# A change to a kernel

A Trainium2 kernel in Tile. Each change is traced through the code before it is run; then its result is given, and at the end why.

## The inputs

From the reference program:

~~~python
D_MODEL = 2048
BATCH = 1
SEQ = 256
DEPTH = 2
N_MIXERS = 2
N_RGLRU = (DEPTH + 1) // 2
N_RWKV = DEPTH // 2
D_FF = 4 * D_MODEL
D_RNN = D_MODEL
RG_HEADS = 8
RG_BLOCK = D_RNN // RG_HEADS
CONV_W = 4
RG_C = 8.0
RW_HEAD = 64
RW_HEADS = D_MODEL // RW_HEAD
DECAY_LORA = 96
AAA_LORA = 96
GATE_LORA = 256
RMS_EPS = 1e-6
GN_EPS = 64e-5
kernel_name = 'hybrid_rglru_rwkv7_sqrelu_trunk'
~~~

The reference program's inputs, by name, type and shape:

~~~text
x: float32 [1, 256, 2048]
norm_mix_g: float32 [2, 2048]
norm_mlp_g: float32 [2, 2048]
w_mlp_up: float32 [2, 2048, 8192]
w_mlp_down: float32 [2, 8192, 2048]
final_norm_g: float32 [2048]
rg_w_in: float32 [1, 2048, 4096]
rg_conv_w: float32 [1, 4, 2048]
rg_conv_b: float32 [1, 2048]
rg_gx_w: float32 [1, 8, 256, 256]
rg_gx_b: float32 [1, 2048]
rg_ga_w: float32 [1, 8, 256, 256]
rg_ga_b: float32 [1, 2048]
rg_lambda: float32 [1, 2048]
rg_w_out: float32 [1, 2048, 2048]
rw_mu: float32 [1, 6, 2048]
rw_w_rkv: float32 [1, 3, 2048, 2048]
rw_w0: float32 [1, 2048]
rw_w1: float32 [1, 2048, 96]
rw_w2: float32 [1, 96, 2048]
rw_a0: float32 [1, 2048]
rw_a1: float32 [1, 2048, 96]
rw_a2: float32 [1, 96, 2048]
rw_g1: float32 [1, 2048, 256]
rw_g2: float32 [1, 256, 2048]
rw_k_k: float32 [1, 2048]
rw_k_a: float32 [1, 2048]
rw_r_k: float32 [1, 32, 64]
rw_ln_g: float32 [1, 2048]
rw_ln_b: float32 [1, 2048]
rw_w_out: float32 [1, 2048, 2048]
~~~

## The kernel

This version passes the check below. Parts that the changes do not touch are left out, as marked.

~~~python
import math
from contextlib import ExitStack
import numpy as np
import concourse.bass as bass
import concourse.tile as tile
from concourse import mybir
from concourse._compat import with_exitstack
F32 = mybir.dt.float32
F32R = mybir.dt.float32r
AF = mybir.ActivationFunctionType
ALU = mybir.AluOpType
PSUM = bass.MemoryType.PSUM
P = 128
D = 2048
NF = D // P
NP = NF // 2
S = 256
T = 64
NCH = S // T
# ... lines 20 to 22 left out
KK_EPS2 = 1e-24
VECS = [
# ... lines 25 to 27 left out
    "w0", "a0", "k_k", "k_a", "r_k", "ln_g", "ln_b",
]
DERIVED = ["hgx", "hga", "c", "nc", "hw0", "ha0", "kah", "kam", "nkk", *(f"om{j}" for j in range(6))]
class Lanes:
    def __init__(self):
        self.lanes = {}
    def add(self, lane, gen):
        self.lanes.setdefault(lane, []).append(gen)
# ... lines 36 to 46 left out
            for lane in lanes or list(self.lanes):
                self.step(lane)
@with_exitstack
def trunk(ctx: ExitStack, tc: tile.TileContext, A: dict, out: bass.AP):
    nc = tc.nc
    act, dve, pe = nc.scalar.activation, nc.vector, nc.tensor
    def pool(name, side="right"):
        return tc.tile_pool(name=name, bufs=1, side=side, reuse_waits="tile")
    cp = ctx.enter_context(tc.tile_pool(name="cp", bufs=1))
    wp = ctx.enter_context(tc.tile_pool(name="wp", bufs=1))
    kp = ctx.enter_context(tc.tile_pool(name="kp", bufs=1))
    pp = ctx.enter_context(tc.tile_pool(name="pp", bufs=2, space=PSUM))
    dp = ctx.enter_context(tc.tile_pool(name="dp", bufs=1, space=bass.MemoryType.DRAM))
    def o_(name):
        return kp.tile([P, 2, 2 * S], F32R, tag="o", bufs=12, name=name)
    def x_(name, shape, dt=F32):
        return kp.tile(shape, dt, tag="x", bufs=8, name=name)
    def t_(name, shape=(P, 2, S), dt=F32):
        return kp.tile(list(shape), dt, tag="t", bufs=8, name=name)
    def w_(name, shape):
        return kp.tile(shape, F32, tag="w", bufs=2, name=name)
    def xm_(name):
# ... lines 69 to 82 stand in the diff
    Dv = cp.tile([P, len(DERIVED), NF], F32, name="Dv")
    def der(name, f=None):
        i = DERIVED.index(name)
        return Dv[:, i, :] if f is None else Dv[:, i, f : f + 1]
    def vall(name):
        return V[:, VECS.index(name), :]
    def derive():
        dve.tensor_scalar(der("hgx"), vall("gxb"), 0.5, None, op0=ALU.mult)
        dve.tensor_scalar(der("hga"), vall("gab"), 0.5, None, op0=ALU.mult)
        dve.tensor_scalar(der("hw0"), vall("w0"), 0.5, None, op0=ALU.mult)
        dve.tensor_scalar(der("ha0"), vall("a0"), 0.5, None, op0=ALU.mult)
        dve.tensor_scalar(der("kah"), vall("k_a"), 0.5, None, op0=ALU.mult)
        dve.tensor_scalar(der("kam"), vall("k_a"), -0.5, 1.0, op0=ALU.mult, op1=ALU.add)
        dve.tensor_scalar(der("nkk"), vall("k_k"), -0.5, None, op0=ALU.mult)
        i, j = VECS.index("mu0"), DERIVED.index("om0")
        dve.tensor_scalar(Dv[:, j : j + 6], V[:, i : i + 6], -1.0, 1.0, op0=ALU.mult, op1=ALU.add)
        yield
        lt = t_("lt", [P, 5, NF])
        lam = vall("lam")
        dve.scalar_tensor_tensor(lt[:, 0], lam, -1.0, lam, op0=ALU.mult, op1=ALU.max)
        act(lt[:, 1], lt[:, 0], AF.Exp, scale=-1.0)
        dve.tensor_scalar(lt[:, 2], lt[:, 1], 2.0, None, op0=ALU.add)
# ... lines 105 to 119 left out
    def split_x(hi, lo, src):
        nc.scalar.copy(out=hi, in_=src)
        dve.tensor_tensor(out=lo, in0=src, in1=hi.bitcast(F32), op=ALU.subtract)
    plan, ready = [], []
    AHEAD = 2
# ... lines 125 to 133 left out
    def ahead(m):
        while len(ready) < min(used[0] + m, len(plan)):
            n = len(ready)
            raw = wp.tile([P, 8 * P], F32, tag="raw", bufs=3, name=f"raw_{n}")
            hi, lo = (wp.tile([P, 8 * P], F32R, tag=m, bufs=AHEAD + 1, name=f"{m}_{n}") for m in ("hi", "lo"))
            nc.sync.dma_start(out=raw, in_=plan[n])
            split_x(hi, lo, raw)
            ready.append((hi, lo))
# ... lines 142 to 145 left out
    def mm3(ps, whi, wlo, xhl, start, stop, **kw):
        pe.matmul(ps, lhsT=whi, rhs=xhl[:, 0:S], start=start, stop=False, **kw)
        pe.matmul(ps, lhsT=whi, rhs=xhl[:, S : 2 * S], start=False, stop=False, **kw)
        pe.matmul(ps, lhsT=wlo, rhs=xhl[:, 0:S], start=False, stop=stop, **kw)
    def linear(pairs, ops, name, evict, rate=0.5, wide=False, mid=None, halves=()):
        n = len(ops)
        due = 0.0
        pairs = list(pairs)
        def between():
            nonlocal due
            due += rate
            while due >= 1.0:
                lanes.step()
                due -= 1.0
        def psum(p):
            if p in halves:
                return pp.tile([P, 2, 2, S], F32, tag="big", name=f"ps_{name}_{p}")
            return pp.tile([P, 2, S], F32, tag="lin", name=f"ps_{name}_{p}")
        def product(p, ps, j, hi, lo, i):
            o = slice(i % 8 * P, (i % 8 + 1) * P)
            if p in halves:
                pe.matmul(ps[:, j], lhsT=hi[:, o], rhs=ops[i], start=i == 0, stop=i == n - 1, skip_group_check=True)
                pe.matmul(
                    ps[:, j, 0], lhsT=lo[:, o], rhs=ops[i][:, 0:S], start=False, stop=i == n - 1, skip_group_check=True
# ... lines 170 to 175 stand in the diff
            for c in range(n // 8):
                chunks = [next_chunk() for _ in range(3)]
                for k in range(8):
                    for m, (hi, lo) in enumerate(chunks):
                        product(pairs[m // 2], tiles[pairs[m // 2]], m % 2, hi, lo, c * 8 + k)
                    if c:
                        between()
        for p in pairs:
            ps = tiles.get(p) or psum(p)
            at = (0, 1)
            if wide and p == pairs[0]:
                at = ()
            elif wide and p == pairs[1]:
                at = (1,)
            for c in range(n // 8):
# ... lines 191 to 197 stand in the diff
                    mid()
            evict(p, ps)
    def ops_of(tiles):
        return [t[:, j, :] for t in tiles for j in range(2)]
    hs0 = ExitStack()
    hp = hs0.enter_context(pool("h0"))
    h = [hp.tile([P, 4, S], F32, name=f"h_{q}") for q in range(4)]
    def hpair(p):
        return h[p // 2][:, 2 * (p % 2) : 2 * (p % 2) + 2, :]
    class SumSq:
        def __init__(self, name):
            self.name, self.n = name, 0
            self.acc = kp.tile([P, 2, S], F32, tag="acc", name=f"acc_{name}")
        def add(self, hp):
            if self.n == 0:
                act(self.acc, hp, AF.Square)
            else:
                self.sq = t_(f"sq_{self.name}_{self.n}")
                act(self.sq, hp, AF.Square)
                if self.n < NP - 1:
                    dve.tensor_tensor(out=self.acc, in0=self.acc, in1=self.sq, op=ALU.add)
            self.n += 1
        def parts(self):
            return [t[:, j, :] for t in (self.acc, self.sq) for j in range(2)]
        def mean(self):
            ps = pp.tile([P, S], F32, tag="sm", name=f"ms_{self.name}")
            for i, t in enumerate(self.parts()):
                pe.matmul(ps, lhsT=ones_d, rhs=t, start=i == 0, stop=i == 3)
            return ps
    def row_(name):
        return kp.tile([P, S], F32, tag="row", name=name)
    def rstd_cols(ss, name):
        ms = pp.tile([P, 2], F32, tag="sm", name=f"ms_{name}")
        for n, t in enumerate(ss.parts()):
            for i in range(2):
                pe.matmul(
                    ms[:, i : i + 1], lhsT=t[:, i * P : (i + 1) * P], rhs=ones_d[:, 0:1],
                    start=n + i == 0, stop=n == 3, skip_group_check=True,
                )
        r = cp.tile([P, 2], F32, name=f"rc_{name}")
# ... lines 238 to 240 left out
    def rstd_of(ss, name):
        r = rstd_cols(ss, name)
        ps = pp.tile([P, S], F32, tag="sm", name=f"spread_{name}")
        for i in range(2):
            pe.matmul(
                ps[:, i * P : (i + 1) * P], lhsT=r[:, i : i + 1].to_broadcast([P, P]), rhs=ident, start=True, stop=True
            )
        return ps
    def bc2(x):
        return x.unsqueeze(1).to_broadcast([P, 2, S])
    def scaled_op(o, gname, p):
        for j in range(2):
            f = 2 * p + j
            act(o[:, j, 0:S], hpair(p)[:, j, :], AF.Copy, scale=vec(gname, f))
            dve.scalar_tensor_tensor(
                o[:, j, S:], hpair(p)[:, j, :], vec(gname, f), o[:, j, 0:S].bitcast(F32),
# ... lines 257 to 275 left out
    class Mlp:
        def __init__(self, i):
            self.i, self.xt, self.ss = i, [], SumSq(f"mlp{i}")
        def feed(self, p):
            self.xt.append(x_(f"mx{self.i}_{p}", [P, 2, 2 * S], F32R))
            scaled_op(self.xt[-1], f"g_mlp{self.i}", p)
            self.ss.add(hpair(p))
        def run(self, done=None):
# ... lines 284 to 287 left out
            for q in range(4):
                at, most = [], range(NP - (q == 3))
                def up_out(p, ps):
                    s = t_(f"s_{i}_{p}")
                    nc.scalar.copy(out=s, in_=ps[:, :, 0])
                    dve.tensor_tensor(out=s, in0=s, in1=ps[:, :, 1], op=ALU.add)
                    dve.scalar_tensor_tensor(s, s, 0.0, s, op0=ALU.max, op1=ALU.mult)
                    at.append(o_(f"ao_{i}_{p}"))
                    split_x(at[-1][:, :, 0:S], at[-1][:, :, S:], s)
                def down_out(p, ps):
                    t = t_(f"t_{i}_{q}_{p}")
                    whole = ps
                    if p in most:
                        nc.scalar.copy(out=t, in_=ps[:, :, 0])
# ... lines 302 to 307 left out
                linear(range(8 * q, 8 * q + 8), ops_of(self.xt), f"up{i}", up_out, halves=range(4 * NP))
                linear(range(NP), ops_of(at), f"dn{i}_{q}", down_out, halves=most)
    rgs = ExitStack()
    tp = rgs.enter_context(pool("rg"))
    xt = [x_(f"rgx_{p}", [P, 2, 2 * S], F32R) for p in range(NP)]
# ... lines 313 to 318 left out
    nc.sync.dma_start(out=K128, in_=A["k128"])
# ... lines 320 to 323 left out
    def rg_norm():
# ... lines 325 to 328 left out
        nc.scalar.copy(out=r, in_=rstd_of(ss, "rg"))
        rstds.append(r)
# ... lines 331 to 333 left out
    def lru(hd, rp):
        raw = t_(f"graw_{hd}", [P, 8 * P])
        nc.sync.dma_start(out=raw, in_=A["gxa"][hd])
        rc = t_(f"rc_{hd}")
        for j in range(2):
            f = 2 * hd + j
            act(rc[:, j, :], rp[:, j, 4:], AF.Identity, bias=vec("cb", f), scale=vec("cw3", f))
            for k in range(3):
                dve.scalar_tensor_tensor(
                    rc[:, j, :], rp[:, j, k + 1 : k + 1 + S], vec(f"cw{k}", f), rc[:, j, :],
# ... lines 344 to 346 left out
        ro = t_(f"ro_{hd}", [P, 2, 2 * S], F32R)
        split_x(ro[:, :, 0:S], ro[:, :, S:], rc)
        yield
        hi, lo = (t_(f"{n}_{hd}", [P, 8 * P], F32R) for n in ("ghi", "glo"))
        split_x(hi, lo, raw)
        yield
        yield
        psx = pp.tile([P, 4, S], F32, tag="big", name=f"psx_{hd}")
        for m in (2, 3, 0, 1):
            for k in range(2):
                o = (m // 2) * 4 * P + k * 2 * P + (m % 2) * P
                mm3(psx[:, m, :], hi[:, o : o + P], lo[:, o : o + P], ro[:, k, :], k == 0, k == 1)
# ... lines 359 to 385 left out
    def rec_out(hd, ps):
# ... lines 387 to 390 left out
        rp = tp.tile([P, 2, S + 4], F32, tag="rp", bufs=2, name=f"rp_{hd}")
# ... lines 392 to 394 left out
    def gate_out(hd, ps):
        while hd >= 2 and hd - 2 not in finished:
            lanes.step("lru")
        g = xm_(f"gg_{hd}")
        dve.tensor_tensor(out=g, in0=ps, in1=bc2(rstds[0]), op=ALU.mult)
        act(g, g, AF.Gelu_apprx_tanh)
        gates[hd] = g
    for i, (kind, hd) in enumerate(rg_order):
        linear([hd], xops, kind, rec_out if kind == "rec" else gate_out, 1.5 if i == 0 else 1.1)
    lanes.drain()
    rgs.close()
    mlp = Mlp(0)
    def add_to_h(p, ps):
        for i in range(2):
            dve.tensor_tensor(out=hpair(p), in0=hpair(p), in1=ps[:, :, i], op=ALU.add)
    def rg_out(p, ps):
        add_to_h(p, ps)
        mlp.feed(p)
    linear(range(NP), ops_of(yt), "rgout", rg_out, halves=range(NP))
    hD = [dp.tile([P, 4, S], F32, name=f"hD_{q}") for q in range(4)]
    kD, rD, vD, tD = (
        [dp.tile([P, 2, S], F32, name=f"{n}_{p}") for p in range(NP)] for n in ("kD", "rD", "vD", "tD")
    )
    scD, zrD, bkD, vtD = [], [], [], []
    for hf in range(2):
# ... lines 420 to 429 stand in the diff
        if p == 0:
            nss.append(SumSq("rw"))
        if p == NP - 1:
            ahead(AHEAD + 1)
        nss[0].add(hpair(p))
        if p % 2 == 0:
            xn.append(x_(f"xn_{p // 2}", [P, 4, S]))
        for j in range(2):
            f = 2 * p + j
            act(xn[f // 4][:, f % 4, :], h[f // 4][:, f % 4, :], AF.Copy, scale=vec("g_mix1", f))
        if p % 2:
            nc.gpsimd.dma_start(out=hD[p // 2], in_=h[p // 2])
    mlp.run(norm_feed)
    rstd = rstd_of(nss[0], "rw")
    hs0.close()
    def normed(p):
        n = xn[p // 2][:, 2 * (p % 2) : 2 * (p % 2) + 2, :]
        dve.tensor_tensor(out=n, in0=n, in1=bc2(rstd), op=ALU.mult)
    def mix_pair(j, o, p):
        xm = xm_(f"xm_{j}_{p}")
        for i in range(2):
# ... lines 451 to 453 left out
            dve.scalar_tensor_tensor(
                xm[:, i, 1:], x[:, : S - 1], vec(f"mu{j}", f), xm[:, i, 1:], op0=ALU.mult, op1=ALU.add
            )
        split_x(o[:, :, 0:S], o[:, :, S:], xm)
    def mixer(j, name, ops):
        def make(p):
            ops.append(o_(f"{name}_{p}"))
            mix_pair(j, ops[-1], p)
# ... lines 462 to 470 left out
    for p in range(NP):
        normed(p)
        kops.append(o_(f"xk_{p}"))
        mix_pair(1, kops[p], p)
    def k_out(p, ps):
        ks = t_(f"ks0_{p}")
        nc.scalar.copy(out=ks, in_=ps)
        nc.gpsimd.dma_start(out=kD[p], in_=ks)
    def hidden(j, wd, first, tiles, name, tag, key):
        ps = pp.tile([P, tiles, S], F32, tag=tag, name=f"ps_{name}")
        kc = 8 // tiles
        def products(p, xo, hi, lo):
            for i in range(tiles):
                for k in range(2):
                    o = slice(((2 * p + k) % kc * tiles + i) * P, ((2 * p + k) % kc * tiles + i + 1) * P)
                    mm3(
                        ps[:, i, :], hi[:, o], lo[:, o], xo[:, k, :], p + k + i == 0, p + k == NP,
                        skip_group_check=True,
                    )
        late = None
        for p in range(NP):
            if 2 * p % kc == 0:
                raw = x_(f"raw_{name}_{p}", [P, 8 * P])
                nc.gpsimd.dma_start(out=raw, in_=wd[2 * p // kc])
            xo = t_(f"x{name}_{p}", [P, 2, 2 * S], F32R)
# ... lines 496 to 500 left out
            if 2 * p % kc == 0:
                hi, lo = (x_(f"{n}_{name}_{p}", [P, 8 * P], F32R) for n in ("hi", "lo"))
                split_x(hi, lo, raw)
                yield
            late = p, xo, hi, lo
# ... lines 506 to 508 left out
        if name == "w1":
            t = xm_("t_w1")[:, 0:1, :]
            act(t, src, AF.Tanh)
            src = t
        elif name == "g1":
            t = xm_("t_g1")
            act(t, src, AF.Tanh, scale=0.5)
            dve.tensor_scalar(t, t, 0.5, 0.5, op0=ALU.mult, op1=ALU.add)
            src = t
        if not first:
            hid[key] = kp.tile([P, 2, 2 * S], F32R, tag="hid", bufs=2, name=f"hid_{key}")
        o = hid[key][:, first : first + tiles]
        split_x(o[:, :, 0:S], o[:, :, S:], src)
    r_first, r_others = mixer(0, "xr", rops)
    lanes.add("a", hidden(3, A["wa1"][0], 0, 1, "w1", "sm", "wa"))
    lanes.add("a", hidden(4, A["wa1"][1], 1, 1, "a1", "sm", "wa"))
    lanes.add("a", r_first)
    def r_mid():
        lanes.drain("a")
        r_others()
    linear(range(NP), ops_of(kops), "k", k_out, 1.2, wide=True, mid=r_mid)
# ... lines 530 to 536 stand in the diff
        raw = x_(f"l2raw_{p}", [P, 4 * P])
        nc.sync.dma_start(out=raw, in_=A["lora2"][p])
        ks = pool_now.tile([P, 2, S], F32, tag="ks", bufs=2, name=f"ks_{p}")
        nc.sync.dma_start(out=ks, in_=kD[p])
        rs = pool_now.tile([P, 2, S], F32, tag="rs", bufs=2, name=f"rs_{p}")
        nc.gpsimd.dma_start(out=rs, in_=rD[p])
        loaded[p] = raw, ks, rs
    def prep_loads(up_to):
        asked[0] = max(asked[0], up_to)
        while len(loaded) <= min(asked[0], len(r_there) - 1):
            prep_load(len(loaded))
    def prep(p, j):
        hf, f, f8 = p // 4, 2 * p + j, (2 * p + j) % 8
        if j == 0:
            hl = t_(f"l2_{p}", [P, 2, 4 * P], F32R)
            while p not in loaded:
# ... lines 553 to 559 stand in the diff
                yield
# ... lines 561 to 568 stand in the diff
        pu = pp.tile([P, 2, S], F32, tag="sm", name=f"pu_{f}")
        for i in range(2):
            o = slice((2 * j + i) * P, (2 * j + i + 1) * P)
            mm3(pu[:, i, :], hl[:, 0, o], hl[:, 1, o], hid["wa"][:, i, :], True, True)
        thw = tp.tile([P, S], F32, tag="thw", bufs=2, name=f"thw_{f}")
        tha = tp.tile([P, S], F32, tag="tha", bufs=2, name=f"tha_{f}")
# ... lines 575 to 584 stand in the diff
        Pi = tp.tile([P, S], F32, tag="Pi", bufs=2, name=f"Pi_{f}")
        nc.gpsimd.memset(Pd[:, :, 0:1], 1.0)
        kk = tp.tile([P, S], F32, tag="kk", name=f"kk_{f}")
        act(kk, tha, AF.Identity, bias=der("nkk", f), scale=der("nkk", f))
        act(tha, tha, AF.Identity, bias=der("kam", f), scale=der("kah", f))
        act(Pi, thw, AF.Exp, scale=DECAY)
        act(Pd[:, :, 1:], v4(thw), AF.Exp, scale=-DECAY)
        act(PT[hf][:, f8, :], Pd[:, :, T], AF.Copy)
# ... lines 593 to 612 stand in the diff
            for e in range(2):
                pe.matmul(sc[:, e, c, :], lhsT=bk[parts(e), c, :], rhs=zs[parts(e), c, :], start=True, stop=True)
# ... lines 615 to 635 stand in the diff
        nc.scalar.copy(out=rs, in_=ps)
        nc.gpsimd.dma_start(out=rD[p], in_=rs)
        r_there.append(p)
        prep_loads(0)
        for j in range(2):
# ... lines 641 to 663 stand in the diff
        X = t_(f"X_{hf}", [P, 32, 32])
        nc.gpsimd.memset(X, 0.0)
        nc.gpsimd.memset(X.rearrange("p a b -> p (a b)")[:, 0::33], 1.0)
        for _ in range(6):
            yield
        AD = t_(f"AD_{hf}", [P, 32, 32])
        dve.transpose(AD, M.rearrange("p n t -> p t n"))
        yield
        dve.tensor_tensor(out=AD, in0=AD, in1=rN.unsqueeze(2).to_broadcast([P, 32, 32]), op=ALU.mult)
        yield
        tm = None
        for j in range(31):
            if tm is None or j % 2 == 0:
                tm = tm_tile(hf, j)
            a, b = 31 - j, j + 1
            tv = tm[:, j % 2, : a * b].rearrange("p (a b) -> p a b", b=b)
            dve.tensor_tensor(
                out=tv, in0=AD[:, j + 1 :, j : j + 1].to_broadcast([P, a, b]),
                in1=X[:, j : j + 1, : j + 1].to_broadcast([P, a, b]), op=ALU.mult,
            )
            dve.tensor_tensor(out=X[:, j + 1 :, : j + 1], in0=X[:, j + 1 :, : j + 1], in1=tv, op=ALU.add)
            yield
        Xs[hf] = X
    def tm_tile(hf, j):
        return kp.tile([P, 2, S], F32, tag="acc", name=f"tm_{hf}_{j}")
    def inverse(hf):
        while hf not in Xs:
            yield
        X, rho = Xs[hf], rhos[hf]
        A01 = t_(f"A01_{hf}", [P, 32, 32])
        load_blocks(hf, A01, 1)
        XT = w_(f"XT_{hf}", [P, 32, T])
        nc.gpsimd.memset(XT, 0.0)
        XD = t_(f"XD_{hf}", [P, 32, 32])
        dve.transpose(XD.rearrange("p n i -> p i n"), X)
        XR = t_(f"XR_{hf}", [P, 32, 32])
        dve.transpose(XR.rearrange("p n l -> p l n"), X.rearrange("p i l -> p l i"))
        yield
        for qd in range(4):
            q, d = slice(32 * qd, 32 * qd + 32), qd % 2
            nc.scalar.copy(out=XT[q, :, 32 * d : 32 * d + 32], in_=XD[q])
            if qd % 2:
                for _ in range(2):
                    yield
        dve.tensor_tensor(out=XD, in0=XD, in1=rho.unsqueeze(2).to_broadcast([P, 32, 32]), op=ALU.mult)
        G = t_(f"G_{hf}", [P, 32, 32])
        pq = pp.tile([P, 32, 32], F32, tag="big", name=f"pq_{hf}")
        px = pp.tile([P, 32, 32], F32, tag="big", name=f"px_{hf}")
        qs = [(slice(64 * bh, 64 * bh + 32), slice(64 * bh + 32, 64 * bh + 64)) for bh in range(2)]
        for part in range(4):
            for n in range(8 * part, 8 * part + 8):
                for q0, q1 in qs:
                    pe.matmul(pq[q1, n, :], lhsT=A01[q0, n, :], rhs=XR[q0, n, :], start=True, stop=True)
            if part % 2:
                yield
        for q0, q1 in qs:
            nc.scalar.copy(out=G[q1], in_=pq[q1])
        yield
        yield
        for part in range(4):
            for n in range(8 * part, 8 * part + 8):
                for q0, q1 in qs:
                    pe.matmul(px[q0, n, :], lhsT=G[q1, n, :], rhs=XD[q1, n, :], start=True, stop=True)
            if part % 2:
                yield
        for q0, q1 in qs:
            nc.scalar.copy(out=XT[q0, :, 32:64], in_=px[q0])
        yield
        yield
        XTs[hf] = XT
    v_first, v_others = mixer(2, "xv", vops)
    lanes.add("mix", hidden(5, A["g1"], 0, 2, "g1", "big", "g"))
    lanes.add("mix", v_first)
    for hf in range(2):
        lanes.add("diag", diagonal(hf))
        lanes.add("diag", inverse(hf))
    def v_mid():
        lanes.drain("mix")
        v_others()
    linear(range(NP), ops_of(rops), "r", r_out, 1.6, mid=v_mid)
    def second_pool():
        nonlocal pool_now
        if not tmp_pool and min(prepared) == 2 and not lanes.lanes.get("prep0") and not lanes.lanes.get("prep1"):
            pst.close()
            pool_now = pst.enter_context(pool("core"))
            tmp_pool.append(pool_now)
    v_done = []
    def v_out(p, ps):
        hf, f8 = p // 4, 2 * (p % 4)
        vs = t_(f"vs_{p}")
        nc.scalar.copy(out=vs, in_=ps)
# ... lines 755 to 771 stand in the diff
    def core(hf, s):
# ... lines 773 to 851 stand in the diff
        while (hf, s) not in Ys:
            yield
        Y = Ys[hf, s]
        ps = (4 * hf + 2 * s, 4 * hf + 2 * s + 1)
        TV, hl, raw = {}, {}, {}
        for p in ps:
            TV[p] = x_(f"TV_{p}", [P, 2, 2, S])
            raw[p] = xm_(f"g2raw_{p}").rearrange("p a b -> p (a b)")
# ... lines 860 to 866 stand in the diff
        dve.tensor_reduce(out=gs, in_=sq, op=ALU.add, axis=mybir.AxisListType.X)
        act(gs, gs, AF.Sqrt, scale=1.0 / T, bias=eps[:, 1:2])
        yield
        dve.reciprocal(out=gs, in_=gs)
        dve.tensor_tensor(out=yv, in0=yv, in1=gs.unsqueeze(2).to_broadcast([P, 16, T]), op=ALU.mult)
        for p in ps:
            hl[p] = x_(f"g2_{p}", [P, 2, 4 * P], F32R)
            split_x(hl[p][:, 0], hl[p][:, 1], raw[p])
        yield
        for p in ps:
            tl, vl = TV[p][:, 0], TV[p][:, 1]
# ... lines 878 to 885 stand in the diff
                    o = slice((2 * j + k) * P, (2 * j + k + 1) * P)
                    mm3(pb[:, 2 + j, :], hl[p][:, 0, o], hl[p][:, 1, o], hid["g"][:, k, :], k == 0, k == 1)
            y = xm_(f"yv_{p}")
            for j in range(2):
                f = 2 * p + j
                act(y[:, j, :], pn[:, j, :], AF.Identity, bias=vec("ln_b", f), scale=vec("ln_g", f))
            dve.tensor_tensor(out=vl, in0=pb[:, 0:2, :], in1=vl, op=ALU.mult)
            yield
            dve.tensor_tensor(out=y, in0=y, in1=vl, op=ALU.add)
            dve.tensor_tensor(out=y, in0=y, in1=pb[:, 2:4, :], op=ALU.mult)
            yt[p] = o_(f"ry_{p}")
            split_x(yt[p][:, :, 0:S], yt[p][:, :, S:], y)
            yield
    for s in range(2):
        lanes.add(f"core{s}", core(0, s))
        lanes.add(f"core{s}", output(0, s))
    linear(range(NP), ops_of(vops), "v", v_out, 1.2)
    lanes.drain()
    pst.close()
    hs1 = ExitStack()
    hp = pool_now = hs1.enter_context(pool("h1"))
# ... lines 907 to 925 left out
    linear(range(NP), ops_of([yt[p] for p in range(4, 8)]), "rwo1", w_out1, halves=range(NP))
    fss, hgs, res = [], {}, {}
    def turn(p):
        ps = pp.tile([P, 2, 2 * P], F32, tag="sm", name=f"turn_{p}")
        for j in range(2):
            for i in range(2):
                o = slice(i * P, (i + 1) * P)
                pe.transpose(ps[:, i, j * P : (j + 1) * P], hgs[p][:, j, o], ident)
        if p % 2 == 0:
            res[p // 2] = x_(f"res_{p // 2}", [P, 2, 4 * P])
        nc.scalar.copy(out=res[p // 2][:, :, 2 * P * (p % 2) : 2 * P * (p % 2 + 1)], in_=ps)
    def done(p):
        if p == 0:
            fss.append(SumSq("fin"))
# ... lines 940 to 942 left out
        hgs[p] = t_(f"hg_{p}")
        for j in range(2):
            act(hgs[p][:, j, :], hpair(p)[:, j, :], AF.Copy, scale=vec("g_fin", 2 * p + j))
# ... lines 946 to 955 left out
def layout(a):
    c = np.ascontiguousarray
# ... lines 958 to 960 left out
    def pad_cols(w):
        return np.pad(w, ((0, 0), (0, P - w.shape[1])))
    def pad_rows(w):
        return np.pad(w, ((0, P - w.shape[0]), (0, 0)))
    f32 = np.float32
    o = {}
    o["x"] = c(a["x"][0].T.reshape(NF, P, S).transpose(1, 0, 2))
    rows = [
        a["norm_mix_g"][0], a["norm_mlp_g"][0], a["norm_mix_g"][1], a["norm_mlp_g"][1], a["final_norm_g"],
        *a["rg_conv_w"][0], a["rg_conv_b"][0], a["rg_gx_b"][0], a["rg_ga_b"][0], a["rg_lambda"][0],
        *a["rw_mu"][0], a["rw_w0"][0], a["rw_a0"][0], a["rw_k_k"][0], a["rw_k_a"][0],
        a["rw_r_k"][0].reshape(D), a["rw_ln_g"][0], a["rw_ln_b"][0],
    ]
    o["vecs"] = c(np.stack(rows).reshape(len(rows), NF, P).transpose(2, 0, 1))
    o["w_in"] = chunks(a["rg_w_in"][0])
    gxa = np.stack([a["rg_gx_w"][0], a["rg_ga_w"][0]], 1)
    o["gxa"] = c(gxa.reshape(8, 2, 2, P, 2 * P).transpose(0, 3, 1, 2, 4)).reshape(8, P, 8 * P)
    o["rg_out"] = chunks(a["rg_w_out"][0])
    for i in range(2):
        o[f"up{i}"] = chunks(a["w_mlp_up"][i])
        o[f"down{i}"] = chunks(a["w_mlp_down"][i])
    for i in range(3):
        o[f"rkv{i}"] = chunks(a["rw_w_rkv"][0, i])
    o["wa1"] = chunks(np.concatenate([pad_cols(a["rw_w1"][0]), pad_cols(a["rw_a1"][0])], 1))
    o["g1"] = c(a["rw_g1"][0].reshape(4, 4, P, 2 * P).transpose(0, 2, 1, 3)).reshape(4, P, 8 * P)
    wa = np.stack([pad_rows(a["rw_w2"][0]), pad_rows(a["rw_a2"][0])])
    o["lora2"] = c(wa.reshape(2, P, NP, 2, P).transpose(2, 1, 3, 0, 4)).reshape(NP, P, 4 * P)
    o["g2"] = c(a["rw_g2"][0].reshape(2, P, NP, 2, P).transpose(2, 1, 3, 0, 4)).reshape(NP, P, 4 * P)
    o["rw_out"] = chunks(a["rw_w_out"][0])
    i = np.arange(P)
# ... lines 991 to 998 stand in the diff
    import concourse.bacc as _bacc
    nc = _bacc.Bacc("TRN2", target_bir_lowering=False, num_devices=1)
    A = {
        n: nc.dram_tensor(f"in_{n}", v.shape, mybir.dt.from_np(v.dtype), kind="ExternalInput").ap()
        for n, v in arrays.items()
    }
    A["up"], A["down"] = ([A[f"{n}{i}"] for i in range(2)] for n in ("up", "down"))
    A["rkv"] = [A[f"rkv{i}"] for i in range(3)]
    out = nc.dram_tensor("out", (S, D), F32, kind="ExternalOutput").ap()
    return nc, A, out
def kernel(**inputs):
    from concourse.bass_utils import run_bass_kernel_spmd as _run
    arrays = layout({n: np.asarray(v) for n, v in inputs.items()})
    nc, A, out = build(arrays)
    with tile.TileContext(nc) as tc:
        trunk(tc, A, out)
    r = _run(nc, [{f"in_{n}": v for n, v in arrays.items()}], core_ids=[0])
    got = r.results[0]["out"]
    return got.reshape(1, S, D)
~~~

## The check

Each version is built for the chip and then run in the instruction-level simulator with its race detector on. The run must end, and the outputs must be finite and agree with the reference within bounds. A version can fail by a data race, a semaphore race, a deadlock, NaN or inf, wrong values, a read of memory that it has not written, or a refusal by the build. The simulator fills memory that was never written with NaN and refuses most reads of bytes that still belong to an earlier tile. Tile gives a tile its slot at its first write; tiles of one tag take their slots in the order in which the code first writes them, while other ready work may be reordered; a deadlock over slots is found when the kernel is built. The race detector takes semaphore waits and drains, with what follows from them, as order. Queue order serves between TensorE's matmuls and transposes, except in the row-tile case below; on another engine it does not order a compute instruction's write after an earlier compute instruction's read, whatever the distance. It also counts as data races, when nothing orders them, two engines on one PSUM bank and 32-partition quadrant, reads included; two matmuls from different row tiles of one tiling mode into one bank and quadrant; and two Pool instructions in which different Q7 cores both read or both write the same 16 partitions, the cores being counted from each operand's start partition. A wait on an engine's compute instruction covers its earlier compute instructions. Most reads of SBUF or PSUM bytes last written under another tensor's name are refused, padding included.

## Change 1, to the kernel above

~~~diff
--- before.py
+++ after.py
@@ -69,14 +69,12 @@
         return kp.tile([P, 2, S], F32, tag="xm", bufs=2, name=name)
     V = cp.tile([P, len(VECS), NF], F32, name="V")
     nc.sync.dma_start(out=V, in_=A["vecs"])
-    K128 = cp.tile([P, 6, P], F32, name="K128")
-    ident, center, ones_d, ones_h = (K128[:, i, :] for i in range(4))
-    smask = K128[:, 4:6, :]
+    K128 = cp.tile([P, 5, P], F32, name="K128")
+    ident, center, ones_d, ones_h, smask = (K128[:, i, :] for i in range(5))
     cmask = cp.tile([P, S], F32, name="cmask")
     eps = cp.tile([P, 2], F32, name="eps")
     dve.memset(eps[:, 0:1], RMS_EPS)
     dve.memset(eps[:, 1:2], GN_EPS)
-    heads2 = ones_h[:, 0 : 2 * T : T]
     def vec(name, f):
         i = VECS.index(name)
         return V[:, i, f : f + 1]
@@ -170,6 +168,15 @@
                 )
                 return
             mm3(ps[:, j, :], hi[:, o], lo[:, o], ops[i], i == 0 and j == 0, i == n - 1, skip_group_check=True)
+        def two(ps, hi, lo, i):
+            for part in range(2):
+                for m in (i, i + 1):
+                    o = slice(m % 8 * P, (m % 8 + 1) * P)
+                    kw = {"stop": m == n - 1, "skip_group_check": True}
+                    if part == 0:
+                        pe.matmul(ps, lhsT=hi[:, o], rhs=ops[m], start=m == 0, **kw)
+                    else:
+                        pe.matmul(ps[:, 0], lhsT=lo[:, o], rhs=ops[m][:, 0:S], start=False, **kw)
         tiles = {}
         if wide:
             tiles = {p: psum(p) for p in pairs[:2]}
@@ -191,7 +198,10 @@
                 for j in at:
                     hi, lo = next_chunk()
                     for k in range(8):
-                        product(p, ps, j, hi, lo, c * 8 + k)
+                        if p not in halves:
+                            product(p, ps, j, hi, lo, c * 8 + k)
+                        elif k % 2:
+                            two(ps[:, j], hi, lo, c * 8 + k - 1)
                         if k % 4 == 3:
                             between()
                 if mid and c == 0 and p == pairs[-1]:
@@ -420,10 +430,10 @@
         scD.append(dp.tile([P, NCH, 8, 2, P], F32, name=f"scD_{hf}"))
         zrD.append(dp.tile([P, NCH, 8, P], F32, name=f"zrD_{hf}"))
         bkD.append(dp.tile([P, NCH - 1, 8, P], F32, name=f"bkD_{hf}"))
-        vtD.append(dp.tile([S, 8, P], F32, name=f"vtD_{hf}"))
+        vtD.append(dp.tile([P, NCH, 8, T], F32, name=f"vtD_{hf}"))
     hid = {}
     PT = [kp.tile([P, 8, NCH], F32, name=f"PT_{hf}") for hf in range(2)]
-    SS = [kp.tile([P, 8, 2, 2], F32, name=f"SS_{hf}") for hf in range(2)]
+    SS = [kp.tile([P, NCH, 8], F32, name=f"SS_{hf}") for hf in range(2)]
     xn = []
     nss = []
     def norm_feed(p):
@@ -530,7 +540,6 @@
     pst = ExitStack()
     pool_now = pst.enter_context(pool("prep"))
     v4 = lambda t: t.rearrange("p (c t) -> p c t", t=T)
-    v22 = lambda t: t.rearrange("p (c q t) -> p c q t", q=2, t=T)
     parts = lambda par: slice(64 * par, 64 * par + 64)
     prepared, shared, loaded, asked, r_there = [0] * NP, {}, {}, [0], []
     def prep_load(p):
@@ -553,7 +562,7 @@
                 yield
             raw, ks, rs = loaded[p]
             split_x(hl[:, 0], hl[:, 1], raw)
-            shared[p] = hl, ks, rs, t_(f"ZR_{p}", [P, 2, NCH, 2, T]), t_(f"BKT_{p}", [P, NCH - 1, 2, P])
+            shared[p] = hl, ks, rs, t_(f"ZR_{p}", [P, 2, NCH, 2, T]), t_(f"BKT_{p}", [P, 2, NCH - 1, P])
             yield
         else:
             while p not in shared:
@@ -561,8 +570,9 @@
             for _ in range(5):
                 yield
         hl, ks, rs, ZR, BKT = shared[p]
+        BKT = BKT[:, j]
         tp = pool_now
-        zr = ZR[:, j].rearrange("p (c q) s t -> p c (q s) t", q=2)
+        zr = ZR[:, j]
         sq = row_(f"ksq_{f}")
         act(sq, ks[:, j, :], AF.Square, scale=vec("k_k", f))
         yield
@@ -575,10 +585,14 @@
         act(thw, pu[:, 0, :], AF.Tanh, bias=der("hw0", f), scale=0.5)
         act(tha, pu[:, 1, :], AF.Tanh, bias=der("ha0", f), scale=0.5)
         act(thw, thw, AF.Identity, bias=1.0)
-        pn = pp.tile([P, 2, 2], F32, tag="sm", name=f"pn_{f}")
+        pn = pp.tile([P, NCH], F32, tag="sm", name=f"pn_{f}")
         for c in range(NCH):
-            pe.matmul(pn[parts(1 - c % 2), :, c // 2], lhsT=sq[:, c * T : (c + 1) * T], rhs=heads2, start=True, stop=True)
-        dve.tensor_scalar(SS[hf][:, f8], pn, KK_EPS2, None, op0=ALU.max)
+            for e in range(2):
+                pe.matmul(
+                    pn[parts(e), c : c + 1], lhsT=sq[:, c * T : (c + 1) * T], rhs=ones_h[:, T * e : T * e + 1],
+                    start=True, stop=True,
+                )
+        dve.tensor_scalar(SS[hf][:, :, f8], pn, KK_EPS2, None, op0=ALU.max)
         yield
         dve.tensor_tensor_scan(thw, cmask, thw, 0.0, op0=ALU.mult, op1=ALU.add)
         Pd = tp.tile([P, NCH, T + 1], F32, tag="Pd", bufs=2, name=f"Pd_{f}")
@@ -593,20 +607,20 @@
         yield
         dve.tensor_tensor(out=kk, in0=kk, in1=ks[:, j, :], op=ALU.mult)
         dve.tensor_tensor(out=tha, in0=tha, in1=ks[:, j, :], op=ALU.mult)
-        BK = tp.tile([P, 2, 4, T], F32, tag="BK", bufs=2, name=f"BK_{f}")
-        dve.tensor_tensor(out=BK[:, :, 1:3, :], in0=v22(kk), in1=v22(Pi), op=ALU.mult)
-        dve.tensor_tensor(out=BK[:, :, 0:4:3, :], in0=v22(tha), in1=v22(Pi), op=ALU.mult)
-        yield
-        pd0 = Pd[:, :, 0:T].rearrange("p (c q) t -> p c q t", q=2)
-        pd1 = Pd[:, :, 1:].rearrange("p (c q) t -> p c q t", q=2)
-        dve.scalar_tensor_tensor(zr[:, :, 1:3, :], v22(ks[:, j, :]), vec("k_k", f), pd0, op0=ALU.mult, op1=ALU.mult)
-        dve.tensor_tensor(out=zr[:, :, 0:4:3, :], in0=v22(rs[:, j, :]), in1=pd1, op=ALU.mult)
+        BK = tp.tile([P, NCH, 2, T], F32, tag="BK", bufs=2, name=f"BK_{f}")
+        dve.tensor_tensor(out=BK[:, :, 1, :], in0=v4(kk), in1=v4(Pi), op=ALU.mult)
+        dve.tensor_tensor(out=BK[:, :, 0, :], in0=v4(tha), in1=v4(Pi), op=ALU.mult)
+        yield
+        dve.scalar_tensor_tensor(
+            zr[:, :, 1, :], v4(ks[:, j, :]), vec("k_k", f), Pd[:, :, 0:T], op0=ALU.mult, op1=ALU.mult
+        )
+        dve.tensor_tensor(out=zr[:, :, 0, :], in0=v4(rs[:, j, :]), in1=Pd[:, :, 1:], op=ALU.mult)
         dve.scalar_tensor_tensor(rs[:, j, :], rs[:, j, :], vec("r_k", f), tha, op0=ALU.mult, op1=ALU.mult)
         if j == 0:
             prep_loads(p + 1)
         for _ in range(3):
             yield
-        bk = BK.rearrange("p c (q s) t -> p (c q) (s t)", q=2)
+        bk = BK.rearrange("p c s t -> p c (s t)")
         zs = ZR[:, j].rearrange("p c s t -> p c (s t)")
         sc = pp.tile([P, 2, NCH, P], F32, tag="big", name=f"sc_{f}")
         for c in range(NCH):
@@ -615,21 +629,21 @@
         pt = pp.tile([P, NCH - 1, P], F32, tag="sm", name=f"pt_{f}")
         for c in range(NCH - 1):
             pe.transpose(pt[:, c, :], bk[:, c, :], ident)
-        nc.scalar.copy(out=BKT[:, :, j, :], in_=pt)
+        nc.scalar.copy(out=BKT, in_=pt)
         SC = x_(f"SC_{f}", [P, NCH, 2, P])
         for e in range(2):
             dve.tensor_tensor(
-                out=SC[:, :, e, :].rearrange("p (c q) s -> p c q s", q=2),
-                in0=sc[:, e].rearrange("p (c q) s -> p c q s", q=2),
-                in1=smask.unsqueeze(1).to_broadcast([P, 2, 2, P]), op=ALU.mult,
+                out=SC[:, :, e, :], in0=sc[:, e], in1=smask.unsqueeze(1).to_broadcast([P, NCH, P]), op=ALU.mult
             )
         yield
-        nc.gpsimd.dma_start(out=scD[hf][:, :, f8], in_=SC)
+        for k in range(2):
+            for e in range(2):
+                nc.gpsimd.dma_start(out=scD[hf][parts(e), :, f8, k], in_=SC[parts(k), :, e])
+                nc.gpsimd.dma_start(out=bkD[hf][parts(e), :, f8, T * k : T * k + T], in_=BKT[parts(k), :, parts(e)])
         nc.gpsimd.dma_start(out=zrD[hf][:, :, f8, :], in_=ZR[:, j].rearrange("p c s t -> p c (s t)"))
         prepared[p] += 1
         if prepared[p] == 2:
             nc.gpsimd.dma_start(out=tD[p], in_=rs)
-            nc.gpsimd.dma_start(out=bkD[hf][:, :, f8 - 1 : f8 + 1, :], in_=BKT)
         yield
     def r_out(p, ps):
         rs = t_(f"rs0_{p}")
@@ -641,23 +655,18 @@
             lanes.add(f"prep{j}", prep(p, j))
     Xs, XTs, rhos, tmp_pool = {}, {}, {}, []
     def load_blocks(hf, dst, which):
-        for qd in range(4):
-            bh, d = qd // 2, qd % 2
-            if which and d:
-                continue
-            q = slice(32 * qd, 32 * qd + 32)
-            o = 64 * bh + 32 * d + 32 * which
-            for c in range(2):
+        for e in range(2):
+            for d in range(2 - which):
+                q, o = T * e + 32 * d, T + 32 * (d + which)
                 nc.gpsimd.dma_start(
-                    out=dst[q].rearrange("p (g c) s -> p g c s", c=2)[:, :, c, :],
-                    in_=scD[hf][q, 2 * c + 1 - bh, :, :, o : o + 32].rearrange("p f e s -> p (f e) s"),
+                    out=dst[q : q + 32], in_=scD[hf][q : q + 32, :, :, 1, o : o + 32].rearrange("p c f s -> p (c f) s")
                 )
     def diagonal(hf):
         while prepared[4 * hf + 3] < 2:
             yield
         M = t_(f"M_{hf}", [P, 32, 32])
         load_blocks(hf, M, 0)
-        rho = rhos[hf] = SS[hf].rearrange("p f e c -> p (f e c)")
+        rho = rhos[hf] = SS[hf].rearrange("p c f -> p (c f)")
         dve.reciprocal(out=rho, in_=rho)
         rN = kp.tile([P, 32], F32, tag="rN", name=f"rN_{hf}")
         dve.transpose(rN, rho)
@@ -755,17 +764,17 @@
         nc.gpsimd.dma_start(out=vD[p], in_=vs)
         def centred():
             yield
-            pc = pp.tile([P, 2, 2, P], F32, tag="sm", name=f"pc_{p}")
+            pc = pp.tile([P, NCH, 2, T], F32, tag="sm", name=f"pc_{p}")
             for j in range(2):
-                for i in range(2):
-                    pe.matmul(
-                        pc[:, i, j, :], lhsT=vs[:, j, i * P : (i + 1) * P], rhs=center, start=True, stop=True
-                    )
-            vt = xm_(f"vt_{p}").rearrange("p a (b c) -> p a b c", b=2)
+                for c in range(NCH):
+                    for e in range(2):
+                        pe.matmul(
+                            pc[parts(e), c, j, :], lhsT=vs[:, j, c * T : (c + 1) * T], rhs=center[:, parts(e)],
+                            start=True, stop=True,
+                        )
+            vt = xm_(f"vt_{p}").rearrange("p a (b c i) -> p (a b) c i", b=2, c=2)
             nc.scalar.copy(out=vt, in_=pc)
-            nc.gpsimd.dma_start(
-                out=vtD[hf].rearrange("(i t) f c -> t i f c", i=2)[:, :, f8 : f8 + 2, :], in_=vt
-            )
+            nc.gpsimd.dma_start(out=vtD[hf][:, :, f8 : f8 + 2], in_=vt)
             v_done.append(p)
         lanes.add("v", centred())
     Ys = {}
@@ -773,79 +782,72 @@
         g = slice(4 * s, 4 * s + 4)
         while hf not in XTs or any(4 * hf + p not in v_done for p in range(2 * s, 2 * s + 2)):
             yield
-        XT, rho = XTs[hf], SS[hf].rearrange("p f e c -> p (f e) c")
+        XT, rho = XTs[hf], SS[hf]
         def load(c):
-            pk = parts(c % 2)
             SC = x_(f"SCc_{hf}_{c}_{s}", [P, 4, 2, P])
+            VZ = x_(f"VZ_{hf}_{c}_{s}", [P, 8 * P])
+            V, U = (VZ[:, 2 * P * i : 2 * P * (i + 1)].rearrange("p (f i) -> p f i", i=T) for i in range(2))
+            ZR = VZ[:, 4 * P :].rearrange("p (f k t) -> p f k t", k=2, t=T)
             nc.gpsimd.dma_start(out=SC, in_=scD[hf][:, c, g])
-            VZ = x_(f"VZ_{hf}_{c}_{s}", [P, 2, 4, P])
-            nc.gpsimd.dma_start(out=VZ[pk, 0], in_=vtD[hf][c * T : (c + 1) * T, g])
+            nc.gpsimd.dma_start(out=V, in_=vtD[hf][:, c, g])
             if c > 0:
-                nc.gpsimd.dma_start(out=VZ[:, 1], in_=zrD[hf][:, c, g])
-            return SC, VZ[:, 0], VZ[:, 1]
+                nc.gpsimd.dma_start(out=VZ[:, 4 * P :], in_=zrD[hf][:, c, g])
+            return SC, V, U, ZR
         while not tmp_pool:
             second_pool()
             yield
-        Sb = pool_now.tile([P, 4, P], F32, tag="Sb", bufs=2, name=f"Sb_{hf}_{s}")
-        nc.gpsimd.memset(Sb, 0.0)
-        Y = Ys[hf, s] = t_(f"Y_{hf}_{s}", [P, 2, 4, P])
+        Sb = pool_now.tile([P, 4, T], F32, tag="Sb", bufs=2, name=f"Sb_{hf}_{s}")
+        Y = Ys[hf, s] = t_(f"Y_{hf}_{s}", [P, NCH, 4, T])
         now = load(0)
         for _ in range(3):
             yield
         for c in range(NCH):
-            par, cc = c % 2, c // 2
-            pk, pb = parts(par), parts(1 - par)
-            zo, ro = (0, T) if par else (T, 0)
-            SC, VU, ZR = now
-            WB = t_(f"WB_{hf}_{c}_{s}", [P, 2, 4, P])
-            Ws, BKT = WB[:, 0], WB[:, 1]
-            if c < NCH - 1:
-                nc.gpsimd.dma_start(out=BKT, in_=bkD[hf][:, c, g])
+            last = c == NCH - 1
+            SC, V, U, ZR = now
+            WB = t_(f"WB_{hf}_{c}_{s}", [P, 8 * P])
+            Ws = WB[:, 0 : 2 * P].rearrange("p (f i) -> p f i", i=T)
+            BKT = WB[:, 4 * P :].rearrange("p (f k j) -> p f k j", k=2, j=T)
+            if not last:
+                nc.gpsimd.dma_start(out=WB[:, 4 * P :], in_=bkD[hf][:, c, g])
                 now = load(c + 1)
-            pwu = pp.tile([P, 2, 4, P], F32, tag="big", name=f"pwu_{hf}_{c}_{s}")
-            pw, pu = pwu[:, 0], pwu[:, 1]
-            es = [(f, e, slice(64 * e, 64 * e + 64)) for f in range(4) for e in range(2)]
+            pwu = pp.tile([P, 2, 2, 4, T], F32, tag="big", name=f"pwu_{hf}_{c}_{s}")
+            pw, pu, py = pwu[:, 0, 0], pwu[:, 0, 1], pwu[:, 1, 0]
+            pS = None if last else pp.tile([P, 4, T], F32, tag="sm", name=f"pS_{hf}_{c}_{s}")
+            es = [(f, e, parts(e), parts(1 - e)) for f in range(4) for e in range(2)]
+            kw = {"skip_group_check": True}
+            for f, e, own, other in es:
+                pe.matmul(pw[own, f], lhsT=SC[own, f, 0, T:], rhs=V[own, f], start=f == 0, stop=c == 0, **kw)
+                pe.matmul(py[other, f], lhsT=SC[own, f, 0, 0:T], rhs=V[own, f], start=f == 0, stop=False, **kw)
+            if not last:
+                for f, e, own, other in es:
+                    pe.matmul(pS[own, f], lhsT=BKT[own, f, 0], rhs=V[own, f], start=f == 0, stop=False, **kw)
             if c > 0:
-                for f in range(4):
-                    pe.matmul(
-                        pw[:, f, :], lhsT=ZR[:, f, :], rhs=Sb[:, f, :], start=f == 0, stop=False, skip_group_check=True
-                    )
-            for f, e, o in es:
+                for f, e, own, other in es:
+                    pe.matmul(pw[own, f], lhsT=ZR[own, f, 1], rhs=Sb[own, f], start=False, stop=True, **kw)
+                    pe.matmul(py[other, f], lhsT=ZR[own, f, 0], rhs=Sb[own, f], start=False, stop=False, **kw)
+            dve.tensor_tensor(
+                out=Ws, in0=pw, in1=rho[:, c, g].unsqueeze(2).to_broadcast([P, 4, T]), op=ALU.mult
+            )
+            yield
+            for f, e, own, other in es:
                 pe.matmul(
-                    pw[pb, f, o], lhsT=SC[pk, f, e, zo : zo + T], rhs=VU[pk, f, o],
-                    start=c == 0 and f + e == 0, stop=True, skip_group_check=True,
+                    pu[own, f], lhsT=XT[own, 8 * c + 4 * s + f, :], rhs=Ws[own, f], start=False, stop=True, **kw
                 )
-            dve.tensor_tensor(
-                out=Ws[pb].rearrange("p f (e i) -> p (f e) i", e=2),
-                in0=pw[pb].rearrange("p f (e i) -> p (f e) i", e=2),
-                in1=rho[pb, 8 * s : 8 * s + 8, cc : cc + 1].to_broadcast([64, 8, T]), op=ALU.mult,
-            )
-            yield
-            for f, e, o in es:
-                pe.matmul(
-                    pu[pb, f, o], lhsT=XT[pb, 2 * (2 * (4 * s + f) + e) + cc, :], rhs=Ws[pb, f, o],
-                    start=True, stop=True,
+            nc.scalar.copy(out=U, in_=pu)
+            yield
+            for f, e, own, other in es:
+                if not last:
+                    pe.matmul(pS[own, f], lhsT=BKT[own, f, 1], rhs=U[own, f], start=False, stop=True, **kw)
+                pe.matmul(py[other, f], lhsT=SC[own, f, 1, 0:T], rhs=U[own, f], start=False, stop=True, **kw)
+            if not last:
+                new = pS
+                if c > 0:
+                    dve.tensor_tensor(out=Sb, in0=Sb, in1=pS, op=ALU.add)
+                    new = Sb
+                dve.tensor_tensor(
+                    out=Sb, in0=new, in1=PT[hf][:, g, c : c + 1].to_broadcast([P, 4, T]), op=ALU.mult
                 )
-            nc.scalar.copy(out=VU[pb], in_=pu[pb])
-            yield
-            if c < NCH - 1:
-                pS = pp.tile([P, 4, T], F32, tag="sm", name=f"pS_{hf}_{c}_{s}")
-                for f, e, o in es:
-                    pe.matmul(pS[o, f, :], lhsT=BKT[:, f, o], rhs=VU[:, f, o], start=True, stop=True)
-                for o in (slice(0, 64), slice(64, 128)):
-                    St, new = Sb[o, :, o], pS[o]
-                    if c > 0:
-                        dve.tensor_tensor(out=St, in0=St, in1=new, op=ALU.add)
-                        new = St
-                    dve.tensor_tensor(
-                        out=St, in0=new, in1=PT[hf][o, g, c : c + 1].to_broadcast([64, 4, T]), op=ALU.mult
-                    )
-            for f, e, o in es:
-                pe.matmul(
-                    pw[pk, f, o], lhsT=SC[:, f, e, ro : ro + T], rhs=VU[:, f, o],
-                    start=c == 0 and f + e == 0, stop=True, skip_group_check=True,
-                )
-            nc.scalar.copy(out=Y[pk, cc], in_=pw[pk])
+            nc.scalar.copy(out=Y[:, c], in_=py)
             yield
     yt = {}
     def output(hf, s):
@@ -860,7 +862,7 @@
             nc.sync.dma_start(out=raw[p], in_=A["g2"][p])
             nc.sync.dma_start(out=TV[p][:, 0], in_=tD[p])
             nc.sync.dma_start(out=TV[p][:, 1], in_=vD[p])
-        yv = Y.rearrange("p c f (e i) -> p (c f e) i", e=2)
+        yv = Y.rearrange("p c f i -> p (c f) i")
         sq = t_(f"ysq_{hf}_{s}", [P, 16, T])
         act(sq, yv, AF.Square)
         gs = kp.tile([P, 16], F32, tag="gs", bufs=2, name=f"gs_{hf}_{s}")
@@ -878,8 +880,13 @@
             pn = pp.tile([P, 2, S], F32, tag="sm", name=f"pyt_{p}")
             pb = pp.tile([P, 4, S], F32, tag="big", name=f"pbo_{p}")
             for j in range(2):
-                for cc in range(2):
-                    pe.transpose(pn[:, j, cc * P : (cc + 1) * P], Y[:, cc, 2 * (p % 2) + j, :], ident)
+                for c in range(NCH):
+                    for e in range(2):
+                        o = parts(1 - e)
+                        pe.matmul(
+                            pn[parts(e), j, c * T : (c + 1) * T], lhsT=Y[o, c, 2 * (p % 2) + j, :], rhs=ident[o, o],
+                            start=True, stop=True,
+                        )
             pe.matmul(pb[:, 0:2, :], lhsT=ones_h, rhs=tl, start=True, stop=True)
             for j in range(2):
                 for k in range(2):
@@ -991,8 +998,8 @@
     eye = np.eye(P, dtype=f32)
     head = (i[:, None] // T == i[None, :] // T).astype(f32)
     s, t = i[:, None] % T, i[None, :] % T
-    smask = [np.where((i[None, :] < T) == (q == 0), s <= t, s < t) for q in range(2)]
-    o["k128"] = c(np.stack([eye, eye - head / T, np.full((P, P), 1.0 / D, f32), head, *smask], 1).astype(f32))
+    smask = np.where(i[None, :] < T, s <= t, s < t)
+    o["k128"] = c(np.stack([eye, eye - head / T, np.full((P, P), 1.0 / D, f32), head, smask], 1).astype(f32))
     o["cmask"] = np.tile((np.arange(S) % T != 0).astype(f32), (P, 1))
     return o
 def build(arrays):
~~~

### Trace

1. Hunks in order.
 - `K128` becomes [P,5,P], with `smask` one [P,P] plane. `heads2` goes.
 - `linear` gains `two`, which pairs chunks k-1 and k for `halves`.
 - `vtD` becomes [P,NCH,8,T] and `SS` becomes [P,NCH,8].
 - prep: `v22` goes. `BKT` becomes [P,2,NCH-1,P], `pn` [P,NCH] (tag sm), `BK` [P,NCH,2,T]. `scD`/`bkD` are stored by head.
 - `load_blocks` takes two or four whole-chunk DMAs.
 - `centred`: `pc` [P,NCH,2,T] (sm).
 - `core` is rewritten: `VZ`, `WB`, `pwu`, `pS`, and `Sb` without its memset.
 - `output`: transposes become 64-row matmuls against `ident[o, o]`.
 - host `smask`.

2. `two`, first trip (i=0): hi with ops[0] has start=True, hi with ops[1] adds, then both lo products go to `ps[:, 0]` with start=False. `ps[:, j]` is 2*256 fp32, which is 2048 bytes, bank j. Middle trip: c=1, k=1 gives i=8, so m=8 and 9, columns 0 and 1 of the second chunk. Last trip: i=14, m=15 carries stop. Does the early stop on the last hi harm the later lo? `last_mm` has no effect on the chip, and `skip_group_check` is set. All sixteen products occur once; n=8 in `rwo1` also pairs evenly.

3. `pn`: lhsT is [128,64], rhs `ones_h[:, 64e:64e+1]`, output partitions 64e..64e+63, column c. Column 64e of the head matrix is one on head e's rows, so the value is head e's squared norm at token 64c+t. Every matmul uses all 128 rows, so the row tile is the same throughout; start=True clears bits only, and no column accumulates. N=1 is already used in `rstd_cols`. The write `SS[hf][:, :, f8]` is [P,4], matching `pn`.

4. prep layout: `zr` is [P,4,2,64], slot 0 r and slot 1 z. `BK` slot 0 is key, slot 1 is b. `sc[:, e, c, :]` has partitions (k,s) and columns (q,t), one 2048-byte bank per e, so the two row tiles e=0 and e=1 do not share a bank. `smask` is s<=t for columns below 64 and s<t above: right for r and z. The broadcast [P,4,128] equals `sc[:, e]`.

5. Stores: `scD[parts(e), :, f8, k]` is [64,4,128], and `SC[parts(k), :, e]` is [64,4,128]. `bkD[parts(e), :, f8, 64k:64k+64]` and `BKT[parts(k), :, parts(e)]` are both [64,3,64]. For k,e in 0..1 all 128 partitions and both k halves are covered, so `core` reads no unwritten DRAM. The old joint `bkD` store waited for `prepared[p] == 2`; now each j stores its own `BKT[:, j]`, so nothing needs the other half.

6. `load_blocks`: which=0 visits q=0,32 and 64,96, with o=64 or 96: diagonal z blocks, k=1. which=1 visits d=0 only, o=96, partitions 64e..64e+31. `inverse` reads `A01[q0]`, exactly those. "(c f)" merges, since the c stride is 8 f strides. Column n=8c+f8 agrees with `rho` "(c f)" and `XT[own, 8 * c + 4 * s + f, :]`.

7. `centred`: `pc` is 4*2*64*4 = 2048 bytes, one bank; each matmul has 128 rows and start=True. `vt` views [P,2,256] as [P,4,2,64], matching `pc` and `vtD[hf][:, :, f8 : f8 + 2]`.

8. `core` PSUM: `pwu` is 2*2*4*64*4 = 4096 bytes, with pw and pu in bank 0 and py in bank 1. Do different row tiles meet in a bank and quadrant? pw, pu and pS write `own` from rows `own`. py writes `other` from rows `own`, so quadrants 2-3 of bank 1 get rows 0-63 only, and quadrants 0-1 rows 64-127 only. None meet.

9. Bits: start at f==0 is issued once per e and clears quadrants 0-1, then 2-3. pw columns f=1..3 overwrite, then add. pu is never started: its columns are clear after pw's start, so start=False overwrites. Queue order and the `Ws` dependency keep it later. pS and py likewise.

10. Engines on one bank: DVE reads pw before `Ws` exists, and pu's matmuls need `Ws`. ACT reads pu before U exists, and the remaining products need U. Matmuls to py meanwhile are in the other bank; Tile also serializes two engines on one bank of a tensor.

11. Unwritten reads: at c=0 `Sb` and ZR are not read (`if c > 0`). `Sb` is first written whole by the multiply from pS. V comes by DMA and U by copy. At c=3 `BKT` is neither loaded nor read, and pS is None.

12. Slots: pS now opens before U, so two cores can hold both sm slots while `pc` waits. Can it lock? Closing pS needs U, XT, `BKT` and `Sb`. `pwu`, `WB` and `VZ` have their first writes earlier in code than pS, and none of this needs another sm tile. `pbo` behind both `pwu` also clears, since pu and py do not need a new sm slot. The t tag holds Y, WB and vs tiles much as before. No cycle is found; the full slot census depends on the `Lanes` body, which is left out.

13. DMA shapes: `out=VZ[:, 4 * P :]` is [128,512] and `zrD[hf][:, c, g]` is [128,4,128]; `WB[:, 4 * P :]` from `bkD` is alike. Element counts and order agree. Whether the builder insists on equal dims is not settled by the printed lines; the Trainium skill does not say. This stays a build risk.

14. Values: `Sb` becomes PT*(Sb+pS), with pS = BKT0ᵀV + BKT1ᵀU, outputs on the head's features. Y on `parts(1 - e)` holds head e. `output` takes lhsT `Y[o]` with `ident[o, o]` and puts it at `parts(e)`, giving [i,t], the same swap undone. Each pn quadrant has one row tile. `pe.matmul` operands share partitions o. DVE operations take at most one PSUM input. Local `V` in `load` and `core` does not touch the closure of `vec`.

15. No fault is certain. The riskiest new access is py sharing `pwu` across heads, opened by `pe.matmul(py[other, f], lhsT=SC[own, f, 0, 0:T], ...)`, always one row tile per quadrant. The remaining doubts are the flattened DMA shapes and the longer hold on sm. The forecast is a pass.

Verdict before the run: it passes the check (chance of passing: 80 in 100).

### Result

The version passed the check. It also gave the right result on a Trainium2 chip.

## Why change 1 passed

A near version was refused by the build:

~~~text
ValueError: Not enough space for pool "prep" with 24.0625 kb per partition, max_allocated=0 in MemoryType.SB. There was 21.90625 kb per partition left
  Pool allocated at kernel.py:541
  line 1023, in kernel: trunk(tc, A, out)
~~~

From that version to this one:

~~~diff
--- before.py
+++ after.py
@@ -555,6 +555,4 @@
         while len(loaded) <= min(asked[0], len(r_there) - 1):
             prep_load(len(loaded))
-    def tp_bk(f):
-        return pool_now.tile([P, NCH - 1, P], F32, tag="BKT", bufs=2, name=f"BKT_{f}")
     def prep(p, j):
         hf, f, f8 = p // 4, 2 * p + j, (2 * p + j) % 8
@@ -565,5 +563,5 @@
             raw, ks, rs = loaded[p]
             split_x(hl[:, 0], hl[:, 1], raw)
-            shared[p] = hl, ks, rs, t_(f"ZR_{p}", [P, 2, NCH, 2, T])
+            shared[p] = hl, ks, rs, t_(f"ZR_{p}", [P, 2, NCH, 2, T]), t_(f"BKT_{p}", [P, 2, NCH - 1, P])
             yield
         else:
@@ -572,6 +570,6 @@
             for _ in range(5):
                 yield
-        hl, ks, rs, ZR = shared[p]
-        BKT = tp_bk(f)
+        hl, ks, rs, ZR, BKT = shared[p]
+        BKT = BKT[:, j]
         tp = pool_now
         zr = ZR[:, j]
~~~

Space was the tightest point. `BKT` stays in the shared tag t: `t_(f"BKT_{p}", [P, 2, NCH - 1, P])` is 2·3·128·4 = 3072 bytes. Tag t is sized to its largest tile, and `ZR` in it is 2·4·2·64·4 = 4096 bytes, so `BKT` adds no bytes there.

The near version gave `BKT` its own tag in the prep pool: two buffers of 3·128·4 = 1536 bytes, 3 KiB. The message reads 24.0625 KiB wanted and 21.90625 left, which is 2.15625 too much. Without those 3 KiB the pool needs 21.0625. The printed tiles give that: ks, rs and BK 4096 bytes each, thw, tha and Pi 2048 each, kk 1024, and Pd 2·1056 with each 1040 bytes padded to a multiple of 32; together 21568 bytes. Had the space left been the same, 0.84375 KiB would remain. The rule comes from the message: a pool must fit what is left per partition.

In `core`, `py` is safe by its shape. Each quadrant of its bank is written from one row half only (`py[other, f]` from `SC[own, f, 0, 0:T]`), and `pwu[:, 1, 0]` is not in the bank of `pw` and `pu`.

The trace in hindsight. Steps 8 to 11 decided the forecast, and their counts hold: 4096 bytes of `pwu`, two banks, one row half per quadrant of `py`. Space was not weighed: no step summed the prep pool, and step 12 only says the t tag holds its tiles "much as before".

Step 1 is false in "pairs chunks k-1 and k": `two` gets one hi/lo chunk and pairs two 128-column blocks inside it, as step 2 then has it.

The result settles step 13's doubt over the flattened DMA shapes, and step 12's over a lock on sm; step 12 rested partly on the left-out `Lanes` body.

To carry over. When a change reshapes a tile that lives in a shared tag, check that it still fits the tag's largest slot; giving it its own tag in a side pool costs its bytes times its buffers, to be added to that pool against the space left.
